# A change to a kernel

A Trainium2 kernel in Tile. Each change is traced through the code before it is run; then its result is given, and at the end why.

## The inputs

From the reference program:

~~~python
D_MODEL = 1024
BATCH = 1
SEQ = 512
DEPTH = 2
N_MIXERS = 2
N_A = (DEPTH + 1) // 2
N_B = DEPTH // 2
N_SUB = 3
D_FF = 2816
FFN_RES = 0.5
EPS = 1e-6
MLA_HEADS = 16
Q_LORA = 384
KV_LORA = 256
QK_NOPE = 64
QK_ROPE = 32
V_HEAD = 64
ROPE_THETA = 10000.0
Q_BLOCK = 128
DIL_GROUPS = ((128, 1), (512, 4), (2048, 16))
N_GROUPS = 3
DIL_HEADS = 16
DIL_HEAD_DIM = 64
DIL_BLOCK = 128
DIL_WIDTH = DIL_HEADS * DIL_HEAD_DIM
N_BUCKETS = 32
MAX_DISTANCE = 2048
kernel_name = "hybrid_mla_dilated_macaron"
_drawn_inputs = setup_inputs
def setup_inputs(seed: int = 0) -> dict:
    key = jax.random.key(seed)
    ks = jax.random.split(key, 20)
    D = D_MODEL
    nrm = lambda k, shape, fan: jax.random.normal(k, shape, jnp.float32) * fan ** -0.5
    return {
        "x": jax.random.normal(ks[0], (BATCH, SEQ, D), jnp.float32),
        "c": jax.random.normal(ks[1], (BATCH, D), jnp.float32),
        "norm_pre": 1.0 + 0.05 * jax.random.normal(ks[2], (DEPTH, N_SUB, D), jnp.float32),
        "norm_post": 1.0 + 0.05 * jax.random.normal(ks[3], (DEPTH, N_SUB, D), jnp.float32),
        "w_mod": nrm(ks[4], (DEPTH, D, N_SUB * 3 * D), D) * 0.5,
        "b_mod": 0.02 * jax.random.normal(ks[5], (DEPTH, N_SUB * 3 * D), jnp.float32),
        "ffn_w_gate": nrm(ks[6], (DEPTH, 2, D, D_FF), D),
        "ffn_w_up": nrm(ks[7], (DEPTH, 2, D, D_FF), D),
        "ffn_w_down": nrm(ks[8], (DEPTH, 2, D_FF, D), D_FF),
        "mla_w_in": nrm(ks[9], (N_A, D, Q_LORA + KV_LORA + QK_ROPE), D),
        "mla_q_norm": 1.0 + 0.05 * jax.random.normal(ks[10], (N_A, Q_LORA), jnp.float32),
        "mla_w_q_up": nrm(ks[11], (N_A, Q_LORA, MLA_HEADS * (QK_NOPE + QK_ROPE)), Q_LORA),
        "mla_kv_norm": 1.0 + 0.05 * jax.random.normal(ks[12], (N_A, KV_LORA), jnp.float32),
        "mla_w_kv_up": nrm(ks[13], (N_A, KV_LORA, MLA_HEADS * (QK_NOPE + V_HEAD)), KV_LORA),
        "mla_w_o": nrm(ks[14], (N_A, MLA_HEADS * V_HEAD, D), MLA_HEADS * V_HEAD),
        "dil_w_in": nrm(ks[15], (N_B, D, N_GROUPS * 3 * DIL_WIDTH), D),
        "dil_w_o": nrm(ks[16], (N_B, DIL_WIDTH, D), DIL_WIDTH),
        "rel_bias": 0.5 * jax.random.normal(ks[17], (N_BUCKETS, N_GROUPS * DIL_HEADS), jnp.float32),
    }
def setup_inputs(seed=0):
    import zlib
    import numpy as np
    out = dict(_drawn_inputs(seed))
    spreads = {}
    factors = {'mla_q_norm': 8.0, 'mla_kv_norm': 3.641}
    for name, (base, spread) in spreads.items():
        noise = np.random.default_rng([zlib.crc32(name.encode()), seed]).standard_normal(out[name].shape)
        drawn = base * np.exp(spread * noise) if base else spread * noise
        out[name] = __import__('jax').numpy.asarray(drawn.astype(out[name].dtype))
    for name, factor in factors.items():
        out[name] = (out[name] * factor).astype(out[name].dtype)
    return out
~~~

## The kernel

This version passes the check below. Parts that the changes do not touch are left out, as marked.

~~~python
from contextlib import ExitStack
import concourse.bass as bass
import concourse.tile as tile
from concourse import mybir
from concourse.masks import make_identity
F32 = mybir.dt.float32
F32R = mybir.dt.float32r
AF = mybir.ActivationFunctionType
ALU = mybir.AluOpType
PSUM = bass.MemoryType.PSUM
PE, ACT, DVE, SP = (getattr(mybir.EngineType, n) for n in ("PE", "Activation", "DVE", "SP"))
P = 128
SEQ = 512
D = 1024
KT = D // P
D_FF = 2816
FT = D_FF // P
GROUPS = ((0, 5), (5, 6), (11, 5), (16, 6))
EPS = 1e-6
PART = 3
# ... lines 21 to 23 left out
SLOTS = 6
KQ = 2
UB = 4
SB = 4
HOT = 400
HEAD = 3
# ... lines 30 to 36 stand in the diff
    return ap.bitcast(F32)
class Halves:
    def __init__(self, parts):
        self.parts = [x.rearrange("p (k c) -> p k c", c=P) for x in parts]
    def __getitem__(self, at):
        rows, k, cols = at
        return self.parts[k // 4][rows, k % 4, cols]
class Sliced:
    def __init__(self, t, src):
        self.t, self.src = t, src
        self.raw = t.ring.tile([P, CH], F32, tag="raw", name="raw", bufs=RAW)
        self.out = [[t.s(F32R), t.s(F32R)] for _ in range(2)]
    def at(self, j):
        return slice(j * SEQ, (j + 1) * SEQ)
    def fetch(self, j):
        self.t.nc.sync.dma_start(self.raw[:, self.at(j)], self.src[:, self.at(j)])
    def top(self, j):
        self.t.nc.scalar.activation(self.out[0][j], self.raw[:, self.at(j)], AF.Copy)
    def low(self, j):
        hi, lo = self.out
        self.t.nc.vector.tensor_tensor(lo[j], self.raw[:, self.at(j)], f(hi[j]), ALU.subtract)
    def parts(self):
        return [Halves(x) for x in self.out]
class Trunk:
    def __init__(self, ctx, tc, a):
        self.ctx, self.tc, self.nc, self.a = ctx, tc, tc.nc, a
        nc = tc.nc
        self.cp = ctx.enter_context(tc.tile_pool(name="const", bufs=1))
        self.ring = ctx.enter_context(tc.tile_pool(name="ring", bufs=SLOTS))
        self.sl = ctx.enter_context(tc.tile_pool(name="sl", bufs=SLICES))
        self.tmp = ctx.enter_context(tc.tile_pool(name="tmp", bufs=2))
        self.ps = ctx.enter_context(tc.tile_pool(name="ps", bufs=4, space=PSUM))
        self.dram = ctx.enter_context(tc.tile_pool(name="dr", bufs=1, space=bass.MemoryType.DRAM))
# ... lines 70 to 76 stand in the diff
        self.gpre = small[:, 144:192].rearrange("p (l n k) -> p l n k", l=2, n=3)
        self.gpost = small[:, 192:240].rearrange("p (l n k) -> p l n k", l=2, n=3)
        self.glat = small[:, 240:245]
        self.ident = self.cp.tile([P, P], F32, name="ident")
        make_identity(nc, self.ident)
        self.ones = self.cp.tile([P, 1], F32, name="ones")
        nc.vector.memset(self.ones, 1.0)
        self.mhalf = self.cp.tile([P, 4], F32, name="mhalf")
        nc.vector.memset(self.mhalf, -0.5)
# ... lines 86 to 91 stand in the diff
        return self.sl.tile([P, SEQ], dtype, tag="s", name="s")
    def t(self, tag, bufs=2):
        return self.tmp.tile([P, SEQ], F32, tag=tag, name=tag, bufs=bufs)
    def load(self, src):
        n = src.shape[-1]
        raw = self.ring.tile([P, CH], F32, tag="raw", name="raw", bufs=RAW)[:, :n]
        self.nc.sync.dma_start(raw, src)
        return raw
    def weights(self, src, flat=False):
        raw = self.load(src)
        n = src.shape[-1]
        hi = self.ring.tile([P, CH], F32R, tag="whi", name="whi")[:, :n]
        lo = self.ring.tile([P, CH], F32R, tag="wlo", name="wlo")[:, :n]
        self.nc.scalar.activation(hi, raw, AF.Copy)
        for r in (slice(0, n // 2), slice(n // 2, n)):
            self.nc.vector.tensor_tensor(lo[:, r], raw[:, r], f(hi[:, r]), ALU.subtract)
        return [t if flat else t.rearrange("p (k c) -> p k c", c=P) for t in (hi, lo)]
# ... lines 109 to 115 left out
    def mm3(self, out, w, m, first, last):
        mm = self.nc.tensor.matmul
        mm(out, w[0], m[0], start=first, stop=False)
        mm(out, w[0], m[1], start=False, stop=False)
        mm(out, w[1], m[0], start=False, stop=last)
        self.count(out.shape[-1] // HT)
    def after(self, n, step):
        self.due.append([n, step])
# ... lines 124 to 131 left out
    def mod_dot(self, raw):
        nc = self.nc
        t = self.tmp.tile([P, 2], F32, tag="mt", name="mt", bufs=4)
        nc.vector.tensor_tensor_reduce(
            raw, raw, self.cs, 1.0, 0.0, ALU.mult, ALU.add, accum_out=t[:, 0:1]
# ... lines 137 to 142 left out
        raw = [self.s(), self.s()]
# ... lines 144 to 169 left out
    def mod_out(self, l, n, k, t, total):
        nc = self.nc
        sub, kind = divmod(n, 3)
# ... lines 173 to 191 left out
        for _ in range(n):
# ... lines 193 to 198 left out
        while (sub.l, sub.i) not in self.rows:
            self.pump()
        self.gb = self.tmp.tile([P, D], F32, tag="gb", name="gb", bufs=1)
# ... lines 202 to 206 left out
    def sums(self, srcs, n, st=None, last=True):
        st, first = st or self.bank("aux"), not st
# ... lines 209 to 219 left out
    def root(self, st, n, width):
        nc = self.nc
        nb = n // P
        with self.tc.high_priority(offset=2 * HOT):
            v = self.tmp.tile([P, 4], F32, tag="ms", name="ms")[:, :nb]
            nc.vector.tensor_scalar(v, st[:, :nb], 1.0 / width, EPS, ALU.mult, ALU.add)
# ... lines 226 to 228 left out
    def spread(self, r, n):
        rb = self.bank("aux")
# ... lines 231 to 243 left out
    def new_h(self):
        self.h = [[self.s(F32R) for k in range(KT)] for p in range(2)]
    def scale(self, sub, k):
        return [m[:, sub.l, sub.i, k : k + 1] for m in (self.A, self.S)]
    def modulate(self, sub, k, lo, hi, src, spare=False):
# ... lines 249 to 252 left out
        if spare:
            nc.scalar.activation(hh, src, AF.Identity, bias=b, scale=a)
            nc.scalar.activation(u, src, AF.Identity, bias=b, scale=a)
            nc.gpsimd.tensor_tensor(hl, u, f(hh), ALU.subtract)
        else:
            nc.vector.tensor_scalar(u, src, a, b, ALU.mult, ALU.add)
            nc.scalar.activation(hh, u, AF.Copy)
            nc.vector.tensor_tensor(hl, u, f(hh), ALU.subtract)
    def square(self, src, junk, total):
        self.nc.scalar.activation(junk, src, AF.Square, scale=D**-0.5, accum_out=total)
    def scale_of(self, ss):
        nc = self.nc
        with self.tc.high_priority(offset=2 * HOT):
            v = self.tmp.tile([P, 2], F32, tag="mv", name="mv", bufs=4)
            nc.vector.scalar_tensor_tensor(v[:, 0:1], ss[:, 0:1], EPS, ss[:, 1:2], ALU.add, ALU.add)
            nc.gpsimd.tensor_tensor(v[:, 1:2], v[:, 0:1], self.mhalf[:, 0:1], ALU.pow)
        return v[:, 1:2]
# ... lines 270 to 276 stand in the diff
            self.square(x[d], out[d], ss[:, d : d + 1])
        r = self.scale_of(ss)
        self.nc.scalar.activation(out[0], x[0], AF.Copy, scale=r)
        self.nc.vector.tensor_scalar(out[1], x[1], r, None, ALU.mult)
    def start(self, sub):
# ... lines 282 to 287 left out
        def fold(k):
            for m in mods:
                self.mod_halves(*m, k, raws.pop((m, k)))
        def feed(us, ks):
# ... lines 292 to 298 stand in the diff
            self.square(x[0], t[0], ss[:, 0:1])
            if last:
                nc.vector.tensor_tensor_reduce(
                    t[1], x[1], x[1], 1.0 / D, 0.0, ALU.mult, ALU.add, accum_out=ss[:, 1:2]
# ... lines 303 to 306 left out
            if last:
                for m, dot in zip(mods, dots):
                    self.mod_sum(*m, 0, dot)
            nc.vector.tensor_scalar(t[0], x[0], r, None, ALU.mult)
            if last:
                nc.scalar.activation(t[1], x[1], AF.Copy, scale=r)
            else:
                nc.vector.tensor_scalar(t[1], x[1], r, None, ALU.mult)
            for k in range(KT):
# ... lines 316 to 318 left out
        def keep(k):
            src, xt[k] = xt[k], self.s()
            nc.scalar.activation(xt[k], src, AF.Copy)
        self.first = sub
        row = self.tmp.tile([P, D], F32, tag="gb", name="gb", bufs=1)[0:1]
        nc.sync.dma_start(row, self.a["c"])
        stream(0)
        raw = [self.load(self.a["w_mod"][*mods[0], 0])]
        stream(1)
        raw.append(self.load(self.a["w_mod"][*mods[1], 0]))
# ... lines 329 to 335 left out
        cb = [self.bank("aux") for d in range(2)]
        one = self.s()[0:1, :P]
        nc.vector.memset(one, 1.0)
        for d in range(2):
            nc.tensor.matmul(cb[d], one, row[:, d * SEQ :][:, :SEQ], start=True, stop=True)
        xt = [self.bank("mm" if k < 4 else "aux") for k in range(KT)]
        units, ks = [], []
        banks = {}
        with self.tc.manual_schedule(engines={ACT, DVE}):
            for d in range(2):
                nc.scalar.activation(self.cs[:, d * SEQ :][:, :SEQ], cb[d], AF.Silu)
# ... lines 347 to 366 left out
        for n, kind in sorted([(n, 1) for n in range(1, START)] + [(n, 0) for n in range(1, KT)]):
            if kind:
# ... lines 369 to 375 left out
                units.append(n)
# ... lines 377 to 380 left out
            self.modulate(sub, n, 0, SEQ, xt[n], n in (3, 5, 7))
            ks.append(n)
            feed(units, (n,))
        for u in units:
            sub.gate_up_out(u, 0, SEQ, banks[u])
    def new_y(self):
        self.y = [[self.s(), self.s()] for _ in range(TT)]
    def y_part(self, i, d, b, first, busy=False):
        nc = self.nc
        with self.tc.high_priority(offset=HOT):
            y = self.y[i][d]
            if not first:
                nc.vector.tensor_tensor(y, b, y, ALU.add)
            elif busy:
                nc.vector.tensor_copy(y, b)
            else:
                nc.scalar.activation(y, b, AF.Copy)
    def y_done(self, i, d):
        with self.tc.high_priority(offset=HOT):
            if d == 0:
                self.ss = self.pair()
            y = self.y[i][d]
            self.square(y, self.t("sq", SB), self.ss[:, d : d + 1])
            self.nc.vector.tensor_tensor(y, y, self.gb[:, d * SEQ : (d + 1) * SEQ], ALU.mult)
    def transition(self, sub, nxt):
        for u in (sub, nxt):
            if u:
                self.settle(u)
        if nxt:
            self.new_h()
        for i in range(TT):
            sub.tail(i)
            self.tile_done(nxt, i)
            if nxt and i % 2:
                self.after(TURN, lambda i=i: self.turn(nxt, i - 1))
            if nxt and i == 1:
                nxt.prepare()
        if nxt:
            for lo in (0, HT):
                for u in range(nxt.heads):
                    nxt.head(u, lo, lo + HT)
        self.count(4 * TURN if not nxt or not nxt.late else 0)
    def tile_done(self, nxt, i):
        nc = self.nc
# ... lines 425 to 436 stand in the diff
            b = self.bank("aux")
            for k in (2 * q, 2 * q + 1):
                for e in range(2):
                    self.nc.tensor.transpose(
                        b[:, k % 2 * HT + e * P :][:, :P],
                        self.y[i + e][k // 4][:, k % 4 * P :][:, :P],
                        self.ident,
                    )
            for k in (2 * q, 2 * q + 1):
# ... lines 446 to 451 stand in the diff
        self.w, self.wd = {}, {}
        self.g = {}
    def group(self, ft):
        return max(q for q, (at, n) in enumerate(GROUPS) if at <= ft)
    def gate_up_load(self, ft, sliced=False):
        t = self.t
        make = t.weights_sliced if sliced else t.weights
# ... lines 459 to 461 left out
    def gate_up_mm(self, ft, lo, hi, banks, ks):
# ... lines 463 to 465 left out
        for k in ks:
            for g in range(2):
                t.mm3(
# ... lines 469 to 472 left out
                    k == KT - 1,
                )
    def gate_up_out(self, ft, lo, hi, banks):
# ... lines 476 to 480 left out
        if j == len(self.g[q][0]):
            for x in self.g[q]:
                x.append(t.s(F32R))
# ... lines 484 to 488 left out
        nc.vector.tensor_tensor(v, s, banks[1], ALU.mult)
        nc.scalar.activation(ghi, v, AF.Copy)
        eng = nc.gpsimd if n < SEQ and ft < HEAD else nc.vector
        eng.tensor_tensor(glo, v, f(ghi), ALU.subtract)
    def head(self, ft, lo, hi):
        banks = [self.t.bank()[:, : hi - lo] for g in range(2)]
        self.gate_up_mm(ft, lo, hi, banks, range(KT))
# ... lines 496 to 506 left out
    def down(self, q, i):
        t = self.t
        at, m = GROUPS[q]
# ... lines 510 to 526 left out
    def rest(self):
        t = self.t
        last = len(GROUPS) - 1
        for q, (at, n) in enumerate(GROUPS):
# ... lines 531 to 537 left out
class Pipe:
    def __init__(self, lag):
        self.lag, self.live = lag, []
# ... lines 541 to 543 left out
    def step(self):
# ... lines 545 to 548 left out
        self.live = [u for u in self.live if u[1]]
    def flush(self):
        while self.live:
            self.step()
class Mixer:
# ... lines 554 to 557 left out
    def out_weights(self, j):
        t = self.t
        if j not in self.wo:
            self.wo[j] = t.weights(t.a[self.w_o][j], flat=True)
    def products(self, b, i, d, js):
        t = self.t
        for j in js:
            self.out_weights(j)
            t.mm3(
                b,
                [x[j][:, i * P : (i + 1) * P] for x in self.o],
                [x[:, d * SEQ : (d + 1) * SEQ] for x in self.wo[j]],
                j in (0, PART),
                j in (PART - 1, KT - 1),
            )
    def part(self, n):
        i, d = divmod(n, 2)
        b = self.t.bank()
        self.products(b, i, d, range(PART))
        self.t.y_part(i, d, b, True, self.busy)
    def tail(self, i):
        t = self.t
        b = [None, None]
        for d in range(2):
            b[d] = t.bank()
            self.products(b[d], i, d, range(PART, KT - (i == 0)))
# ... lines 584 to 586 left out
        if i == 0:
            for d in range(2):
                self.products(b[d], i, d, (KT - 1,))
                t.y_part(i, d, b[d], False)
                t.y_done(i, d)
    def put_o(self, src):
        t, nc = self.t, self.t.nc
        hi, lo = t.s(F32R), t.s(F32R)
        nc.scalar.activation(hi, src, AF.Copy)
        nc.vector.tensor_tensor(lo, src, f(hi), ALU.subtract)
        self.o[0].append(hi)
# ... lines 598 to 603 stand in the diff
    def head(self, u, lo, hi):
        t, nc = self.t, self.t.nc
        n = hi - lo
        if lo == 0:
            if u == 0:
                self.lat, self.sq = {}, {}
                self.latn = {}
                self.cos, self.sin, self.mask = [t.s() for _ in range(3)]
                for q, x in enumerate((self.cos, self.sin, self.mask)):
                    nc.sync.dma_start(x, t.a["mla_tab"][q])
            if u not in self.w:
                self.w[u] = t.weights(t.a["mla_in"][u])
            self.lat[u] = t.s()
        b = t.bank()[:, :n]
        for k in range(KT):
            t.mm3(
                b, [x[:, k, :] for x in self.w[u]], [x[k][:, lo:hi] for x in t.h], k == 0, k == KT - 1
            )
        lat = self.lat[u][:, lo:hi]
        if u == 2:
            t1, t2 = t.t("u", UB)[:, :n], t.t("u", UB)[:, :n]
            r, s = slice(64, 96), slice(96, 128)
            nc.vector.tensor_tensor(t1[r], b[r], self.cos[r, lo:hi], ALU.mult)
            nc.vector.tensor_tensor(t2[r], b[s], self.sin[s, lo:hi], ALU.mult)
            nc.vector.tensor_tensor(lat[r], t1[r], t2[r], ALU.add)
            return
        nc.scalar.activation(lat, b, AF.Copy)
        self.sq[u, lo] = t.sq(lat, n)
        for us, at in (((0, 1), 0), ((3, 4, 5), 2)):
            if u == us[-1]:
                self.norm(us, at, lo, hi)
    def prepare(self):
        self.w = {u: self.t.weights_sliced(self.t.a["mla_in"][u]) for u in range(2)}
    def norm(self, us, at, lo, hi):
# ... lines 638 to 642 left out
        def apply(r):
            rb = t.spread(r, n)
            for j, u in enumerate(us):
                if lo == 0:
                    self.latn[u] = [t.s(F32R) for _ in range(2)]
                hh, hl = [x[:, lo:hi] for x in self.latn[u]]
                v = t.t("u", UB)[:, :n]
                nc.vector.scalar_tensor_tensor(
                    v, self.lat[u][:, lo:hi], t.glat[:, at + j : at + j + 1], rb, ALU.mult, ALU.mult
# ... lines 652 to 661 left out
    def value(self, j, e):
        t = self.t
        if not self.wv:
            self.wv += [t.weights(t.a["mla_v"][k], flat=True) for k in range(2)]
        b = t.bank()
        for k in range(2):
            ls = [x[:, j * P : (j + 1) * P] for x in self.latn[k]]
            t.mm3(b, ls, [x[:, e * SEQ : (e + 1) * SEQ] for x in self.wv[k]], k == 0, k == 1)
        self.v[j, e] = t.s()
        t.nc.scalar.activation(self.v[j, e], b, AF.Copy)
# ... lines 672 to 676 left out
    def key(self, g, p):
# ... lines 678 to 732 left out
    def attend(self, c, i, pipe):
# ... lines 734 to 757 left out
        def turn(i):
            n = (i + 1) * P
            tag = "gg" if i % 2 else "silu"
            ps = [t.bank("aux")]
            ys = [t.t(tag)]
            if i < 2:
                ps.append(ps[0][:, n:])
                ys.append(ys[0][:, n:])
            else:
                ps.append(t.bank("aux"))
                ys.append(t.t(tag))
            for e in range(2):
                for j in range(i + 1):
                    r = slice(j * P, (j + 1) * P)
                    nc.tensor.transpose(ps[e][:, r], box[i][e][:, r], t.ident)
            if i < 2:
                nc.vector.tensor_copy(ys[0][:, : 2 * n], ps[0][:, : 2 * n])
            else:
                nc.scalar.activation(ys[0][:, :n], ps[0][:, :n], AF.Copy)
                nc.vector.tensor_copy(ys[1][:, :n], ps[1][:, :n])
            box[i] = ys
        def weigh(i):
            if i == 0:
                box["o"] = t.bank("aux")
            elif i % 2:
                for q in (i - 1, i):
                    products(q)
            if i == 3:
                self.put_o(box["o"])
# ... lines 787 to 798 left out
        pipe.push(i, score, turn, weigh)
    def rest(self):
# ... lines 801 to 803 left out
        self.key(0, 0)
        self.value(0, 0)
        self.value(1, 0)
        self.key(0, 1)
# ... lines 808 to 810 left out
        self.value(2, 0)
# ... lines 812 to 818 left out
        for ns in ((3, 4, 5), (6, 7)):
            pipe.step()
            for n in ns:
                self.part(n)
# ... lines 823 to 828 stand in the diff
    BLOCKS = (
        (0, ((0, 384, 128, 0), (1, 256, 256, 0))),
        (0, ((2, 128, 256, 0), (3, 0, 256, 0))),
        (1, tuple((j, j * P, P, 256) for j in range(4))),
        (2, tuple((j, j * P, P, 384) for j in range(4))),
    )
    def tables(self):
        t, nc = self.t, self.t.nc
        self.tv = t.dram.tile([3, 16, 384], F32, name="tv")
        hot = [t.s() for _ in range(3)]
# ... lines 839 to 841 left out
        for g in range(3):
            nc.sync.dma_start(hot[g][0:33, 0:384], t.a["dil_hot"][g])
            b = t.bank("aux")
# ... lines 845 to 850 left out
    def bias_of(self, h):
# ... lines 852 to 854 left out
        def put(dst, g, cols):
            v = self.tv[g, h]
            rows = dst.shape[0]
            src = bass.AP(tensor=v.tensor, offset=v.offset, ap=[[1, rows], [1, cols]])
            nc.sync.dma_start(dst, src)
# ... lines 860 to 865 left out
    def order(ap, g):
        if g == 0:
            return ap
        if g == 1:
            return ap.rearrange("p (l r) -> p r l", r=4)
        return ap.rearrange("p (l a j) -> p j a l", a=4, j=4)
    @staticmethod
    def back(ap):
        step, n = ap.ap[-1]
        return bass.AP(
            tensor=ap.tensor, offset=ap.offset + step * (n - 1), ap=[*ap.ap[:-1], [-step, n]]
        )
    @staticmethod
    def split(ap, g):
        if g == 0:
            return ap
# ... lines 882 to 888 stand in the diff
            self.pairs = {}
            self.later = None
        self.tile(0, self.ORDER[u], lo, hi)
    def prepare(self):
        t = self.t
        self.wt = {(0, u): t.weights_sliced(t.a["dil_in"][0, u]) for u in self.ORDER[:2]}
    def tile(self, p, u, lo, hi):
        t, nc = self.t, self.t.nc
        g, kind = divmod(u, 3)
        n = hi - lo
        if lo == 0:
            if (p, u) not in self.wt:
                self.wt[p, u] = t.weights(t.a["dil_in"][p, u])
            self.qkv[p, u] = t.s()
        w = self.wt[p, u]
        b = t.bank()[:, :n]
        for k in range(KT):
            t.mm3(b, [x[:, k, :] for x in w], [x[k][:, lo:hi] for x in t.h], k == 0, k == KT - 1)
        dst = self.qkv[p, u]
# ... lines 908 to 914 stand in the diff
                out, src = dst[:, at : at + part], b
            elif g == 1:
                out = dst.rearrange("p (r l) -> p r l", r=4)[:, :, at : at + part]
                src = self.order(b, 1)
# ... lines 919 to 925 stand in the diff
        if turn:
            turn()
        if kind == 2:
            def turn():
                x = t.bank("aux")
                for j in range(4):
                    r = slice(j * P, (j + 1) * P)
                    nc.tensor.transpose(x[:, r], dst[:, r], t.ident)
                v = self.qkv[p, u] = t.s()
                nc.vector.tensor_copy(v, x)
            self.later = turn
    def scores(self, p, u, tag="mm"):
        t, nc = self.t, self.t.nc
        if u == 0:
            self.pairs.pop(p - 2, None)
            self.pairs[p] = {
                "bias": self.bias.pop(p),
                "m": t.tmp.tile([P, 3, 4, 2], F32, tag="dm", name="dm", bufs=2),
                "z": t.tmp.tile([P, 3, 4, 2], F32, tag="dz", name="dz", bufs=2),
                "y": {},
            }
        pair = self.pairs[p]
        g, blocks = self.BLOCKS[u]
        q, k = self.qkv[p, 3 * g], self.qkv[p, 3 * g + 1]
        s = [t.bank(tag) for _ in range(2)]
        y = [t.t("sq", SB) if u < 2 else t.t("u", UB) for _ in range(2)]
        at = 0
        for i, k0, n, b0 in blocks:
            for e in range(2):
                rows = slice(64 * e, 64 * e + 64)
                nc.tensor.matmul(
                    s[e][:, at : at + n],
                    q[rows, i * P : (i + 1) * P],
                    k[rows, k0 : k0 + n],
                    start=True,
                    stop=True,
                )
            at += n
        for e in range(2):
            pair["y"][u, e] = y[e]
# ... lines 966 to 975 stand in the diff
                    ALU.min,
                    accum_out=pair["m"][:, g, i, e : e + 1],
                )
                at += n
        if u == 3:
            self.tops_out(pair)
    def biases(self, p):
        self.bias[p] = [self.bias_of(2 * p + e) for e in range(2)]
    def natural(self, dram, src):
        nc = self.t.nc
        nc.sync.dma_start(dram[0].rearrange("(j p) v -> p j v", p=P), src[:, 0])
        for a in range(4):
            nc.sync.dma_start(
                dram[1].rearrange("(l a j) v -> a l j v", a=4, j=4)[a], src[32 * a : 32 * a + 32, 2]
            )
    def tops_out(self, pair):
        t = self.t
        m0 = t.dram.tile([2, SEQ, 2], F32, tag="m0", name="m0", bufs=2)
        self.natural(m0, pair["m"])
        x = pair["x"] = t.tmp.tile([P, 2, 4, 2], F32, tag="x4", name="x4", bufs=2)
        t.nc.sync.dma_start(x, m0.rearrange("g (p r) v -> p g r v", r=4))
    def tops(self, pair):
        t, nc = self.t, self.t.nc
        m, x = pair["m"], pair["x"]
        t0 = t.dram.tile([SEQ, 2], F32, tag="t0", name="t0", bufs=2)
        top = t.tmp.tile([P, 3, 4, 2], F32, tag="y4", name="y4", bufs=2)
# ... lines 1002 to 1009 left out
        pair["top"] = top
    def exps(self, p, us):
        nc = self.t.nc
        pair = self.pairs[p]
        for u in us:
            g, blocks = self.BLOCKS[u]
            for e in range(2):
                y = pair["y"][u, e]
                at = 0
                for i, k0, n, b0 in blocks:
                    c = y[:, at : at + n]
                    one = slice(e, e + 1)
                    nc.scalar.activation(
                        c,
                        c,
                        AF.Exp,
                        bias=pair["top"][:, g, i, one],
                        scale=-1.0,
                        accum_out=pair["z"][:, g, i, one],
                    )
                    at += n
    def norm(self, pair):
        t, nc = self.t, self.t.nc
        z = pair["z"]
        z0 = t.dram.tile([2, SEQ, 2], F32, tag="z0", name="z0", bufs=2)
        self.natural(z0, z)
        x = pair["x"] = t.tmp.tile([P, 2, 4, 2], F32, tag="x4", name="x4", bufs=2)
        nc.sync.dma_start(x, z0.rearrange("g (p r) v -> p g r v", r=4))
    def norm_out(self, pair):
        t, nc = self.t, self.t.nc
        x, z = pair["x"], pair["z"]
        d0 = t.dram.tile([2, SEQ], F32, tag="d0", name="d0", bufs=2)
        d = t.tmp.tile([P, 2, 4], F32, tag="w4", name="w4", bufs=2)
        dr = d.rearrange("p e r -> p r e")
        nc.vector.tensor_tensor(dr, x[:, 0], x[:, 1], ALU.add)
        nc.vector.tensor_tensor(dr, dr, z[:, 1], ALU.add)
        nc.vector.reciprocal(d, d)
        nc.sync.dma_start(d0.rearrange("e (p r) -> p e r", r=4), d)
        r = pair["r"] = t.s()
        for e in range(2):
            nc.sync.dma_start(r[64 * e : 64 * e + 64], d0[e : e + 1].broadcast_to([64, SEQ]))
    TURNS = (
# ... lines 1052 to 1056 left out
    def turn(self, p, step):
        self.turn_down(p, step, self.turn_up(p, step))
    def turn_up(self, p, step):
        t, nc = self.t, self.t.nc
        pieces = self.TURNS[step][2]
        y = self.pairs[p]["y"]
        b = [t.bank("aux") for e in range(2)] if pieces else []
        for e, x in enumerate(b):
            for c, (u, j) in enumerate(pieces):
                nc.tensor.transpose(
                    x[:, c * P : (c + 1) * P], y[u, e][:, j * P : (j + 1) * P], t.ident
                )
        return b
# ... lines 1070 to 1076 stand in the diff
                nc.vector.tensor_copy(x[:, :n], b[e][:, :n])
            else:
                nc.vector.transpose(x, self.pairs[p]["y"][3, e])
    def weigh(self, p, step, first=0, last=3):
        t, nc = self.t, self.t.nc
        g, _, _, products = self.TURNS[step]
# ... lines 1083 to 1089 stand in the diff
                out, rhs = pair["acc"][rows], pair[step][e][:, c0 : c0 + n]
                if g == 0:
                    out = out[:, at : at + n]
                elif g == 1:
                    out = self.order(out, 1)[:, at]
                else:
                    out = self.order(out, 2)[:, at]
# ... lines 1097 to 1150 stand in the diff
        t = self.t
        t.gates(self)
        self.of = []
# ... lines 1154 to 1191 stand in the diff
            for n in range(6):
                self.part(n)
            for n, step in enumerate(order):
                self.turn(7, step)
                if n:
                    self.weigh(7, order[n - 1], order[0], order[-1])
                if n in (0, 1):
# ... lines 1199 to 1204 stand in the diff
        t = Trunk(ctx, tc, a)
        subs = [{"ffn": Ffn, "mla": Mla, "dil": Dil}[kind](t, l, i) for kind, l, i in plan]
        first = subs[0]
        t.todo = [
            (s.l, 3 * s.i + n, k)
            for s in subs
            for n in ((2,) if s is first else range(3))
            for k in range(KT)
        ]
        with tc.manual_schedule(engines={SP}):
            t.start(first)
        for s, nxt in zip(subs, subs[1:] + [None]):
            s.rest()
            t.transition(s, nxt)
# ... lines 1219 to 1224 left out
def layout(i):
    import numpy as np
    c = np.ascontiguousarray
    g = {k: np.asarray(v) for k, v in i.items()}
    out = {}
    out["x"] = c(g["x"][0].reshape(TT, P, D))
    def cols(v):
        return v.reshape(-1, P).T
# ... lines 1233 to 1239 left out
    out["w_mod"] = c(g["w_mod"].transpose(0, 2, 1).reshape(2, 9, KT, P, D))
    gu = np.stack([g["ffn_w_gate"], g["ffn_w_up"]], axis=2)
    out["w_gu"] = c(gu.reshape(2, 2, 2, KT, P, FT, P).transpose(0, 1, 5, 2, 4, 3, 6)).reshape(
        2, 2, FT, 2, P, CH
    )
    out["w_down"] = c(g["ffn_w_down"].reshape(2, 2, FT, P, D))
# ... lines 1246 to 1249 left out
    def tiles(w):
        k, n = w.shape[0] // P, w.shape[1] // P
        return c(w.reshape(k, P, n, P).transpose(2, 1, 0, 3)).reshape(n, P, k * P)
    out["mla_in"] = tiles(w)
    kv = g["mla_w_kv_up"][0].reshape(256, 16, 128)
    q = g["mla_w_q_up"][0].reshape(384, 16, 96)
    kn = tiles(kv[:, :, :64].reshape(256, 1024)).reshape(4, 2, P, 256)
    qn = tiles(q[:, :, :64].reshape(384, 1024)).reshape(4, 2, P, 384)
    qr = tiles(q[:, :, 64:].reshape(384, 512))
    out["mla_qk0"] = c(np.concatenate([kn[:, 0], kn[:, 1], qr], axis=2))
    out["mla_qk1"] = c(np.concatenate([qn[:, 0], qn[:, 1]], axis=2))
    out["mla_v"] = c(kv[:, :, 64:].reshape(2, P, 1024))
    out["mla_o"] = c(g["mla_w_o"][0].reshape(KT, P, D))
    ang = np.arange(SEQ, dtype=np.float32)[None, :] * (
# ... lines 1264 to 1266 left out
    cos = np.tile(np.cos(ang), (8, 1))
    sin = np.tile(np.concatenate([-np.sin(ang), np.sin(ang)]), (4, 1))
    mask = np.zeros((P, SEQ))
    mask[:, SEQ - P :] = np.where(np.arange(P)[None, :] <= np.arange(P)[:, None], 0.0, -1e30)
# ... lines 1271 to 1276 stand in the diff
    hot[:, 32, :] = -1e30
    for q, (dil, top, most) in enumerate(((1, 127, 128), (4, 127, 127), (16, 31, 31))):
        for rel in range(most + 1):
            hot[q, bucket(rel * dil), top + rel] = 8.0
# ... lines 1281 to 1284 left out
def kernel(**inputs):
    import numpy as np
    import concourse.bacc as bacc
    from concourse.bass_utils import run_bass_kernel_spmd
    arrays = layout(inputs)
    nc = bacc.Bacc("TRN2", target_bir_lowering=False, num_devices=1)
    a = {
        n: nc.dram_tensor(n, v.shape, mybir.dt.from_np(v.dtype), kind="ExternalInput").ap()
        for n, v in arrays.items()
    }
    a["out"] = nc.dram_tensor("out", (TT, P, D), F32, kind="ExternalOutput").ap()
# ... lines 1296 to 1299 left out
    return np.ascontiguousarray(o.reshape(1, SEQ, D))
~~~

## The check

Each version is built for the chip and then run in the instruction-level simulator with its race detector on. The run must end, and the outputs must be finite and agree with the reference within bounds. A version can fail by a data race, a semaphore race, a deadlock, NaN or inf, wrong values, a read of memory that it has not written, or a refusal by the build. The simulator fills memory that was never written with NaN and refuses most reads of bytes that still belong to an earlier tile. Tile gives a tile its slot at its first write; tiles of one tag take their slots in the order in which the code first writes them, while other ready work may be reordered; a deadlock over slots is found when the kernel is built.

## Change 1, to the kernel above

~~~diff
--- before.py
+++ after.py
@@ -30,7 +30,6 @@
 SPARE = (2, 3)
 TURN = 26
 START = 4
-LEAD = 5
 HT = SEQ // 2
 TT = SEQ // P
 def f(ap):
@@ -70,7 +69,9 @@
         self.due = []
         self.todo = []
         self.rows = {}
-        self.x = self.cp.tile([P, TT, D], F32, name="x")
+        self.parked = {}
+        self.xp = ctx.enter_context(tc.tile_pool(name="xp", bufs=TT))
+        self.x = [self.wide() for i in range(TT)]
         self.cs = self.cp.tile([P, D], F32, name="cs")
         self.small = small = self.cp.tile([P, 144 + 48 + 48 + 5], F32, name="small")
         self.bmod = small[:, 0:144].rearrange("p (l n k) -> p l n k", l=2, n=9)
@@ -86,6 +87,8 @@
         self.A = self.cp.tile([P, 2, 3, KT], F32, name="mA")
         self.S = self.cp.tile([P, 2, 3, KT], F32, name="mS")
         self.G = self.cp.tile([P, 2, 3, KT], F32, name="mG")
+    def wide(self):
+        return self.xp.tile([P, D], F32, tag="x", name="x")
     def bank(self, tag="mm"):
         return self.ps.tile([P, SEQ], F32, tag=tag, name=tag)
     def s(self, dtype=F32):
@@ -270,7 +273,7 @@
     def pair(self):
         return self.tmp.tile([P, 2], F32, tag="ss", name="ss", bufs=6)
     def halves(self, i):
-        return [self.x[:, i, d * SEQ : (d + 1) * SEQ] for d in range(2)]
+        return [self.x[i][:, d * SEQ : (d + 1) * SEQ] for d in range(2)]
     def normal(self, i, out):
         ss, x = self.pair(), self.halves(i)
         for d in range(2):
@@ -292,7 +295,7 @@
             for u in us:
                 sub.gate_up_mm(u, 0, SEQ, banks[u], ks)
         def stream(i):
-            nc.sync.dma_start(self.x[:, i], self.a["x"][i])
+            nc.sync.dma_start(self.x[i], self.a["x"][i])
         def rise(i):
             t, ss, x = [self.s(), self.s()], self.pair(), self.halves(i)
             last = i == TT - 1
@@ -425,12 +428,20 @@
         r = self.scale_of(self.ss)
         for d in range(2):
             c = slice(d * SEQ, (d + 1) * SEQ)
-            x = self.x[:, i, c]
+            x = self.x[i][:, c]
             nc.vector.scalar_tensor_tensor(x, self.y[i][d], r, x, ALU.mult, ALU.add)
             if not nxt:
                 nc.sync.dma_start(self.a["out"][i][:, c], x)
         if nxt:
             self.normal(i, self.y[i])
+            if nxt.parks:
+                self.park(i)
+    def park(self, i):
+        to = self.parked[i] = self.dram.tile([P, D], F32, name=f"park{i}")
+        self.nc.sync.dma_start(to, self.x[i])
+    def unpark(self, i):
+        self.x[i] = self.wide()
+        self.nc.sync.dma_start(self.x[i], self.parked[i])
     def turn(self, nxt, i):
         lo = i * P
         for q in range(KT // 2):
@@ -446,6 +457,7 @@
                 self.modulate(nxt, k, lo, lo + HT, b[:, k % 2 * HT :][:, :HT], k in SPARE)
 class Ffn:
     heads = HEAD
+    parks = False
     late = False
     def __init__(self, t, l, i):
         self.t, self.l, self.i, self.s = t, l, i, 0 if i == 0 else 1
@@ -598,6 +610,7 @@
         self.o[1].append(lo)
 class Mla(Mixer):
     heads = 6
+    parks = False
     late = True
     busy = False
     w_o = "mla_o"
@@ -823,6 +836,7 @@
         pipe.flush()
 class Dil(Mixer):
     heads = 6
+    parks = True
     late = False
     busy = True
     w_o = "dil_o"
@@ -882,7 +896,9 @@
         if g == 1:
             return ap.rearrange("p (r l) -> p r l", r=4)
         return ap.rearrange("p (j a l) -> p j a l", j=4, a=4)
-    ORDER = (0, 1, 3, 4, 6, 7, 2, 5, 8)
+    ORDER = (0, 1, 3, 4, 6, 7)
+    BLOCKS_V = {0: (0, 4), 4: (4, 7)}
+    LAST = (5, 2, 8)
     def head(self, u, lo, hi):
         if lo == 0 and u == 0:
             self.qkv = {}
@@ -908,7 +924,7 @@
         runs = (SEQ, P, 32)[g]
         part = runs * n // SEQ
         at = runs * lo // SEQ
-        if kind:
+        if kind == 1:
             at = runs - at - part
         for q in range(1 if g < 2 else 4):
             if g == 0:
@@ -919,7 +935,7 @@
             else:
                 out = self.split(dst, 2)[:, q, :, at : at + part]
                 src = self.order(b, 2)[:, q]
-            if kind:
+            if kind == 1:
                 src = self.back(src)
             nc.scalar.activation(out, src, AF.Copy)
         turn, self.later = self.later, None
@@ -966,10 +982,14 @@
             at = 0
             for i, k0, n, b0 in blocks:
                 c = slice(at, at + n)
+                a, b, o = [
+                    x.rearrange("p (b c) -> p b c", c=32 if g == 2 else P)
+                    for x in (s[e][:, c], pair["bias"][e][:, b0 : b0 + n], y[e][:, c])
+                ]
                 nc.vector.tensor_tensor_reduce(
-                    y[e][:, c],
-                    s[e][:, c],
-                    pair["bias"][e][:, b0 : b0 + n],
+                    self.back(o),
+                    a,
+                    b,
                     -0.125,
                     3e38,
                     ALU.add,
@@ -1070,7 +1090,7 @@
     def turn_down(self, p, step, b):
         t, nc = self.t, self.t.nc
         _, tag, pieces, _ = self.TURNS[step]
-        out = self.pairs[p][step] = [t.t(tag) for e in range(2)]
+        out = self.pairs[p][step] = [t.t(tag) if step < 2 else t.s() for e in range(2)]
         for e, x in enumerate(out):
             if pieces:
                 n = len(pieces) * P
@@ -1083,7 +1103,6 @@
         pair = self.pairs[p]
         if step == first:
             pair["acc"] = t.bank("aux")
-        v = self.qkv[p, 3 * g + 2]
         for nth, (kt, c0, n, at) in enumerate(products):
             for e in range(2):
                 rows = slice(64 * e, 64 * e + 64)
@@ -1097,54 +1116,108 @@
                     rhs = rhs.rearrange("p (a l) -> p a l", a=4)
                 nc.tensor.matmul(
                     out,
-                    v[:, kt * P + 64 * e :][:, :64],
+                    self.value(p, g, kt, e),
                     rhs,
                     start=step == first and nth == 0,
                     stop=step == last and nth == 3,
                     skip_group_check=True,
                 )
-        if step == last:
-            x = t.s()
-            nc.vector.tensor_tensor(x, pair["acc"], pair["r"], ALU.mult)
-            self.of.append(x)
-    def values(self, p, steps):
-        for n in steps:
-            self.weigh(p, n)
+    def value(self, p, g, kt, e):
+        kt = kt if g else 3 - kt
+        if p == 7:
+            return self.qkv[p, 3 * g + 2][:, kt * P + 64 * e :][:, :64]
+        first = max(q for q in self.BLOCKS_V if q <= p)
+        return self.v[g][kt][:, (p - first) * P + 64 * e :][:, :64]
+    def finish(self, p):
+        t, nc = self.t, self.t.nc
+        x = t.s()
+        nc.vector.tensor_tensor(x, self.pairs[p]["acc"], self.pairs[p]["r"], ALU.mult)
+        self.of.append(x)
+    def loads(self):
+        qk = [[("dil_in", (p, u), (p, u)) for u in self.ORDER] for p in range(8)]
+        for p in range(7):
+            yield from qk[p + 1]
+            if p in self.BLOCKS_V:
+                for g in range(3):
+                    for j in range(4):
+                        yield f"dil_v{p}", (g, j), (p, g, j)
+        for u in self.LAST:
+            yield "dil_in", (7, u), (7, u)
+        for j in range(PART):
+            yield None, j, None
     def ahead(self, n):
-        while self.coming and self.ahead_of < n:
-            p, u = self.coming.pop(0)
-            self.ahead_of += 1
-            if p == "out":
-                self.out_weights(u)
+        t = self.t
+        for name, at, key in [x for x in (next(self.coming, None) for _ in range(n)) if x]:
+            if name is None:
+                self.out_weights(at)
+            elif name == "dil_in":
+                self.wt[key] = t.weights(t.a[name][at])
             else:
-                self.wt[p, u] = self.t.weights(self.t.a["dil_in"][p, u])
+                self.wt[key] = t.weights(t.a[name][at], flat=True)
+    def keys_of(self, h, g, j):
+        return self.order(h, 1)[:, j] if g else h[:, j * P : (j + 1) * P]
+    def value_tile(self, p, g, j):
+        t, nc = self.t, self.t.nc
+        n = (self.BLOCKS_V[p][1] - p) * P
+        if (g, j) == (0, 0):
+            self.made = []
+        if j == 0:
+            wide = [t.wide() for _ in range(2)] if g < 2 else []
+            halves = [x[:, d * SEQ : (d + 1) * SEQ] for x in wide for d in range(2)]
+            self.made.append(halves or [t.s() for _ in range(4)])
+        b = t.bank()[:, :n]
+        for k in range(KT):
+            w = [x[:, k % 2 * n :][:, :n] for x in self.wt[p, g, k // 2]]
+            h = [self.keys_of(x[k], g, j) for x in t.h]
+            t.mm3(b, h, w, k == 0, k == KT - 1)
+            if j == 3 and k % 2:
+                self.ahead(1)
+        dst = self.made[g][j][:, :n]
+        out = t.s()[:, :n] if g == 2 else dst
+        nc.scalar.activation(out, b, AF.Copy)
+        if g == 2:
+            for a in range(4):
+                nc.sync.dma_start(
+                    dst[32 * a : 32 * a + 32], out.rearrange("(l a) v -> a l v", a=4)[a]
+                )
+        if (g, j) == (2, 3):
+            self.v = self.made
     def slot(self, p, n):
         if n == 0:
             if p:
-                b = self.turn_up(p - 1, 2)
-                self.values(p - 1, (0, 1))
+                up = [self.turn_up(p - 1, step) for step in range(2)]
+                for step in range(2):
+                    self.turn_down(p - 1, step, up[step])
             self.scores(p, 0)
             self.scores(p, 1)
             if p:
-                self.turn_down(p - 1, 2, b)
                 self.turn(p - 1, 3)
         elif n == 1:
+            if p == 7:
+                self.scores(p, 2)
+                self.scores(p, 3, "aux")
             if p:
-                self.values(p - 1, (2, 3))
-            self.scores(p, 2)
-            self.scores(p, 3, "aux")
-        elif n == 6:
+                for step in range(4):
+                    self.weigh(p - 1, step)
+            if p < 7:
+                self.scores(p, 2)
+                self.scores(p, 3, "aux")
+        elif n == 4:
             self.biases(p + 1)
-        elif n > 6:
-            self.turn(p, n - 7)
+        elif n == 5:
+            self.turn(p, 2)
     def beside(self, p, n):
-        if n == 3:
+        if n == 1 and p:
+            self.norm_out(self.pairs[p - 1])
+        elif n == 2 and p:
+            self.finish(p - 1)
+        elif n == 3:
             self.tops(self.pairs[p])
+            self.exps(p, (2,))
         elif n == 4:
-            self.exps(p, (2,))
-        elif n == 5:
             self.exps(p, (0, 1))
-        elif n == 6:
+    def behind(self, p, n):
+        if n == 5:
             self.exps(p, (3,))
             self.norm(self.pairs[p])
     def rest(self):
@@ -1154,38 +1227,36 @@
         self.bias = {}
         self.tables()
         self.biases(0)
-        tiles = [(0, u) for u in self.ORDER[6:]] + [(p, u) for p in range(1, 8) for u in self.ORDER]
-        self.coming = tiles + [("out", j) for j in range(PART)]
-        self.ahead_of = 0
+        self.coming = self.loads()
         with t.tc.manual_schedule(engines={PE, ACT, DVE}):
-            for at, (p, u) in enumerate(tiles):
-                n = self.ORDER.index(u)
-                if p:
-                    self.slot(p - 1, n)
-                if (p, n) == (7, 8):
-                    self.scores(7, 0)
-                self.ahead(at + LEAD)
-                if p:
-                    self.beside(p - 1, n)
-                self.tile(p, u, 0, SEQ)
-                if p and n == 8:
-                    self.norm_out(self.pairs[p - 1])
+            self.ahead(4)
+            for p in range(7):
+                values = [(p, g, j) for g in range(3) for j in range(4) if p in self.BLOCKS_V]
+                for n, at in enumerate([(p + 1, u) for u in self.ORDER] + values):
+                    self.slot(p, n)
+                    if n < 8:
+                        self.ahead(1)
+                    self.beside(p, n)
+                    if n < 6:
+                        self.tile(*at, 0, SEQ)
+                    else:
+                        self.value_tile(*at)
+                    self.behind(p, n)
+            for n, u in enumerate(self.LAST):
+                self.slot(7, n)
+                self.ahead(1)
+                self.beside(7, n)
+                self.tile(7, u, 0, SEQ)
         self.later()
-        b = self.turn_up(6, 2)
-        self.values(6, (0, 1))
-        self.turn_down(6, 2, b)
-        self.turn(6, 3)
-        self.scores(7, 1)
         for x in self.of[:PART]:
             self.put_o(x)
         t.new_y()
-        self.scores(7, 2)
-        self.values(6, (2, 3))
-        self.scores(7, 3)
         self.tops(self.pairs[7])
         for x in self.of[PART:]:
             self.put_o(x)
-        self.exps(7, range(4))
+        for i in range(TT):
+            t.unpark(i)
+        self.exps(7, (2, 0, 1, 3))
         self.norm(self.pairs[7])
         order = (2, 0, 1, 3)
         with t.tc.manual_schedule(engines={PE, DVE}):
@@ -1199,6 +1270,7 @@
                     self.part(6 + n)
             self.norm_out(self.pairs[7])
             self.weigh(7, order[-1], order[0], order[-1])
+            self.finish(7)
         self.put_o(self.of[-1])
 def build(tc, a, plan):
     with ExitStack() as ctx:
@@ -1271,6 +1343,9 @@
     out["mla_tab"] = np.stack([cos, sin, mask]).astype(np.float32)
     w = g["dil_w_in"][0].reshape(1024, 3, 3, 8, 128).transpose(0, 3, 1, 2, 4).reshape(1024, 9216)
     out["dil_in"] = tiles(w).reshape(8, 9, P, CH)
+    w = g["dil_w_in"][0].reshape(4, 2, P, 3, 3, D)[:, :, :, :, 2].transpose(3, 0, 2, 1, 4)
+    for p, (at, end) in Dil.BLOCKS_V.items():
+        out[f"dil_v{p}"] = c(w[..., at * P : end * P]).reshape(3, 4, P, 2 * (end - at) * P)
     out["dil_o"] = c(g["dil_w_o"][0].reshape(KT, P, D))
     out["rel_bias"] = c(g["rel_bias"])
     hot = np.zeros((3, 33, 384), np.float32)
~~~

### Trace

**1. Hunks in order.**
- `LEAD` goes.
- `self.x` turns from one const tile into `TT` = 4 `wide()` tiles of pool `xp`, tag "x". `halves`, `stream` and `tile_done` index it as a list.
- `park`/`unpark` copy x to DRAM tiles and back; `parks` is True only for `Dil`.
- `ORDER` shrinks to six q/k tiles; `BLOCKS_V` and `LAST` are new.
- Only `kind == 1` is reversed now. `scores` writes y through `self.back(o)`.
- `turn_down` takes `t.s()` for steps 2 and 3.
- `weigh` reads values through `value`; `finish` is split off.
- `loads`/`ahead` become a generator that fills ring tags "raw", "whi", "wlo".
- `value_tile` makes the values of four or three pairs at once, with "mm" banks, wide tiles and slices.
- `slot`, `beside`, `behind` and `rest` are reordered. `layout` adds `dil_v0` and `dil_v4`.

**2. Space and x.** `xp` is 4 × 4096 bytes = 16 KiB per partition, the size of the removed const tile `[P, TT, D]`. The next four wide tiles are those of `value_tile(0, ...)`, two for g = 0 and two for g = 1. They wait for the last readers of x, which are `normal` and the `dma_start(to, self.x[i])` of `park`, all issued in the transition before. The block at p = 4 needs the first block's wide tiles back; their last reader is `weigh(3, ...)` in `slot(4, 1)`, ahead of n = 6. `unpark` follows `weigh(6, ...)` in `slot(7, 1)`. No read of x falls between park and unpark in the printed lines.

**3. Does un-reversing keep keys and values matched?** For g = 0, k position tile 3 holds tokens 127..0. `back(o)` with c = 128 makes each block ascending, and `kt = 3 - kt` picks the value tile of tokens 0..127. For g = 1 the tile is residue j and kt is kept. For g = 2 the reversal runs over 32 columns, the length of an l run. `keys_of` gives partitions in (l a) order, and the four DMAs put row 4l + a at 32a + l, the (a l) order of `split`. These agree.

**4. Layout.** `reshape(4, 2, P, 3, 3, D)[:, :, :, :, 2]` is (kk, k2, P, g, D). Transposed it is (g, kk, P, k2, D), reshaped to 2n columns. `w = x[:, k % 2 * n :][:, :n]` from `wt[p, g, k // 2]` reads it the same way: n is 512 for p = 0 and 384 for p = 4, so a load is 1024 or 768 columns. A bank holds 512 fp32, so both outputs fit (the Trainium skill's PSUM page: one matmul output stays within one 2 KiB bank).

**5. DMA with partition step 4.** The source of the g = 2 copies steps four rows in dim 0 and one element after it. The Trainium skill's DMA page says the partition comes from dim 0 only; no later dim steps partitions here.

**6. How many weights are live in the ring?** `ring` has `bufs=SLOTS`, and `SLOTS = 6`; `whi` and `wlo` in `weights` pass no `bufs` of their own. So load m can take its "whi" slot only after load m − 6 was read for the last time. Loads are numbered from `self.ahead(4)`:
- p = 0: n = 0..7 issue 8 loads, and `if j == 3 and k % 2` issues 4 in each of three groups, 12 in all. Issued: 4 + 20 = 24. Used: 6 q/k tiles and 12 value quarters = 18. Left: 6.
- In p = 0 itself, live is 6 after n = 7 (g0 q0..q3, g1 q0, q1), and each load in j == 3 follows the last use of one quarter. It fits.
- p = 1: starts with six live. At n = 0 `self.ahead(1)` is a seventh. Its `activation(hi, raw, AF.Copy)` waits for the matmuls of `tile(2, 0)`. Those need a "mm" bank, and the scores that used it are read by DVE in `slot`, before the ahead. PE therefore finishes the tile and ACT goes on. A stall, not a cycle.
- p = 2, 3: six issued and six used in each, so still six live.

**7. The block at p = 4.** Before it: 24 + 18 = 42 issued, 36 used, live #37..#42, which are the tiles of pair 5. n = 0..5 issue #43..#48, namely g0 q0..q3, g1 q0, g1 q1, while #37..#42 are used up. Then:
- n = 6: `ahead(1)` issues #49 (g1 q2), which needs #43 (g0 q0) free. n = 7: #50 needs #44.
- The last use of g0 q0 is `value_tile(4, 0, 3)`, k = 1. ACT runs in code order under `manual_schedule(engines={PE, ACT, DVE})`, so it stands at the hi of #49, before the copy of value tile (0, 0).
- PE needs banks for (0, 0), (0, 1), (0, 2), (0, 3): four "mm" banks, and `ps` has `bufs=4`. PE reaches (0, 3) and frees q0, then q1, q2 and q3.

Does that resolve it? #49 and #50 go through, and the copies of (0, 0), (0, 1), (0, 2) run. Inside (0, 3) the aheads at k = 1, 3, 5, 7 issue #51, #52, #53, #54. #51 takes the slot of g0 q2 and #52 that of g0 q3. #53 needs #47, which is g1 q0.

**8. Following #53.** The last reader of g1 q0 is `value_tile(4, 1, 3)` at k = 1, since every j of g = 1 reads all four quarters. PE runs (1, 0), (1, 1), (1, 2) in the three banks whose copies ran. For (1, 3) `b = t.bank()` needs the bank of (0, 3). That bank is read by `nc.scalar.activation(out, b, AF.Copy)`, placed after the k loop, hence behind the hi of #53 in ACT's order. ACT waits for PE's (1, 3), and PE's (1, 3) waits for ACT. Nothing else can free it: the other three banks are held by (1, 0..2), whose copies come later still on ACT. The left-out lines called from `count` use their own tiles, and no printed line takes a copy out of this order.

**9. Remaining places.** At p = 7, `value` reads `qkv[7, 3g + 2]`. `self.later` turns g = 1 and g = 0 on the next tiles, and `self.later()` after the loop turns g = 2; `weigh(7, ...)` comes after that. `finish(7)` precedes `put_o(self.of[-1])`. `SLICES` is left out, so the slice total cannot be formed; six q/k tiles per pair in place of nine lower that part, while V and the turned slices raise another.

**10. Weighing.** The index, layout and lifetime changes hold as traced. The prefetch count does not: it grows by two in each value block (4, then 6, with 8 wanted) against six slots. In the second block it closes a cycle through the "mm" banks and ACT's fixed order. It depends on no timing, because the three engines are held to code order. The build's slot allocation should find it before anything runs; the forecast is a deadlock.

Verdict before the run: it deadlocks (chance of passing: 6 in 100).

### Result

The version deadlocked.

~~~text
DeadlockException: Deadlock detected!
Tile gb_17904 (needed by I-17905, InstDMACopy from kernel.py::205) is waiting for a slot of tag 'gb' (without tag= or offset=, a tile's tag is its name) of pool 'tmp' (bufs=1); all of that tag's slots are held by gb_11854.
Tile whi_14538 (needed by I-14540, InstActivation from kernel.py::108) is waiting for a slot of tag 'whi' (without tag= or offset=, a tile's tag is its name) of pool 'ring' (bufs=6); all of that tag's slots are held by whi_14299, whi_14358, whi_14411, whi_14446, whi_14512, whi_14525.
Tile raw_14683 (needed by I-14684, InstDMACopy from kernel.py::101) is waiting for a slot of tag 'raw' (without tag= or offset=, a tile's tag is its name) of pool 'ring' (bufs=5); all of that tag's slots are held by raw_14536, raw_14549, raw_14644, raw_14657, raw_14670.
Tile mm_14637 (needed by I-14638, InstMatmult from kernel.py::121) is waiting for a slot of tag 'mm' (without tag= or offset=, a tile's tag is its name) of pool 'ps' (bufs=4); all of that tag's slots are held by mm_14503, mm_14559, mm_14585, mm_14611.
If the tiles on a line above must be live at the same time, raise bufs= for their tag or give some of them another tag.
  line 1371, in kernel: with tile.TileContext(nc) as tc:
~~~

## Trying a fix

Steps 6 to 8 found it: `whi_14538` is #53, held off by six slots; `mm_14503` is the bank of (0, 3), and `mm_14637` that of (1, 3). A repair must remove the two surplus prefetches at p = 4, leaving p = 0, which starts from `self.ahead(4)`, unchanged.

~~~diff
--- before.py
+++ after.py
@@ -1235,5 +1235,5 @@
                 for n, at in enumerate([(p + 1, u) for u in self.ORDER] + values):
                     self.slot(p, n)
-                    if n < 8:
+                    if n < (6 if p else 8):
                         self.ahead(1)
                     self.beside(p, n)
~~~

At p = 4 six loads now meet six uses, then each load in j == 3 replaces a quarter just read for the last time, so six stay live. Issued: 24 + 18 + 18 + 12 = 72, exactly what `loads` yields (42 + 24 + 3 + 3), so none is missing. The left-out `SLICES` total and the values of the new layout remain untested, since the build never got past this point; that keeps the chance moderate. Chance of passing: 72 in 100.

The patched version passed the check.

The pass confirms that the two extra prefetches at p = 4 were the fault, and shows that no second fault lay behind it in the check; the patched version was not run on a chip. The patch cures the fault. It gives up two loads of prefetch distance from p = 4 on. The `self.ahead(1)` calls in the `LAST` loop find nothing left with or without the patch, since all 72 loads are asked for by the end of p = 6. The surplus prefetches need not be removed in every repair: two more slots for "whi" and "wlo" would also break this cycle, if SBUF has the room. That was not run.

## Why change 1 failed

The deciding rule comes from the code: `manual_schedule(engines={PE, ACT, DVE})` keeps each of these engines in code order, and a ring slot frees only after its tile's last reader. So a prefetch on ACT may wait only for a matmul that PE can reach without a copy placed later on ACT. Before the change, `self.ahead_of < n` with `n` = `at + LEAD` and `LEAD = 5` tied the loads issued to the tile in hand, so the distance could not grow from pair to pair.

On a chip. The build stops while the instructions are being ordered, so no program exists and nothing reaches a chip.

The trace in hindsight. Steps 6 to 8 decided it: the forecast cycle is the one in the message, and those steps hold where the printed lines show them.

Step 8's words on `count` ("use their own tiles") rest on left-out lines, as do `TURNS` behind step 3's `kt` match and `SLICES` in step 9. The failing run settles only the ring cycle, since the build stopped there. The patched version leaves the value indexing, park and unpark, and the slices as they were, and its pass supports them in the simulator.

To carry over. When a prefetch into a fixed ring is moved to new consumers under a fixed engine order, count loads issued minus weights fully used at each call, across every repeat of the block. Check that a load past the slot count does not stand on ACT ahead of the copy that frees the bank its own release needs.
